# Weight streaming after the first tile: upper halves re-rounded on the Scalar engine from reloaded raw weights, lower halves fetched from DRAM into a two-slot buffer

A Trainium2 kernel in raw Bass, reviewed for correctness before it was run.

## The reference

~~~python
import jax, jax.numpy as jnp
from jax import lax
import numpy as np
D_MODEL = 1024
BATCH = 1
SEQ = 2048
DEPTH = 1
CHUNK = 64
GM_BLOCK = 128
GM_HEADS = 4
GM_HEAD_DIM = 128
GM_DIM = GM_HEADS * GM_HEAD_DIM
HG_HEADS = 4
HG_DK = 128
HG_DV = 128
HG_FDIM = HG_HEADS * HG_DK
HG_IDIM = HG_HEADS * HG_DV
N_BRANCH = 2
D_FF = 2816
CONV_W = 3
EPS = 1e-6
TINY = 1e-30
LB_MAX = 0.999
IN_SIZES = (GM_DIM, GM_DIM, HG_FDIM, HG_FDIM, HG_IDIM, HG_IDIM, N_BRANCH * D_MODEL)
IN_COLS = 2 * GM_DIM + 2 * HG_FDIM + 2 * HG_IDIM + N_BRANCH * D_MODEL
kernel_name = "hybrid_gmlp_hgrn2_convffn_trunk"
def _split_cols(z, sizes):
    outs, start = [], 0
    for s in sizes:
        outs.append(z[..., start:start + s])
        start += s
    return outs
def _rmsnorm(x, g):
    xf = x.astype(jnp.float32)
    r = lax.rsqrt(jnp.mean(xf * xf, axis=-1, keepdims=True) + EPS)
    return (xf * r).astype(x.dtype) * g
def _layernorm(x, g, b):
    xf = x.astype(jnp.float32)
    mu = jnp.mean(xf, axis=-1, keepdims=True)
    var = jnp.mean(jnp.square(xf - mu), axis=-1, keepdims=True)
    return ((xf - mu) * lax.rsqrt(var + EPS)).astype(x.dtype) * g + b
def _gmlp_branch(u, v, ln_g, ln_b, ws, bs):
    B, S, _ = v.shape
    nb = S // GM_BLOCK
    v = _layernorm(v, ln_g, ln_b)
    vb = v.reshape(B, nb, GM_BLOCK, GM_HEADS, GM_HEAD_DIM)
    pos = jnp.arange(GM_BLOCK) // CHUNK
    mask = pos[:, None] >= pos[None, :]
    w = jnp.where(mask[None], ws, 0.0).astype(v.dtype)
    mixed = jnp.einsum('hij,bnjhd->bnihd', w, vb) + bs.T[None, None, :, :, None]
    return u * mixed.reshape(B, S, GM_DIM)
def _hgrn2_chunk_step(state, inp):
    q, k, g, v = inp
    C = q.shape[2]
    G = jnp.cumsum(g, axis=2)
    causal = jnp.tril(jnp.ones((C, C), dtype=bool))[None, None, :, :, None]
    diff = G[:, :, :, None, :] - G[:, :, None, :, :]
    decay = jnp.where(causal, jnp.exp(jnp.minimum(diff, 0.0)), 0.0)
    A = jnp.einsum('bhid,bhijd,bhjd->bhij', q, decay, k)
    o = jnp.einsum('bhij,bhje->bhie', A, v) + jnp.einsum('bhid,bhde->bhie', q * jnp.exp(G), state)
    G_last = G[:, :, -1:, :]
    state = jnp.exp(G_last[:, :, 0, :])[..., None] * state + \
        jnp.einsum('bhjd,bhje->bhde', k * jnp.exp(G_last - G), v)
    return state, o
def _hgrn2_branch(q, f, i, og, lb, norm_g):
    B, S, _ = q.shape
    nc = S // CHUNK
    out_dtype = i.dtype
    qf = jax.nn.silu(q.astype(jnp.float32))
    ff = f.astype(jnp.float32)
    lb = jnp.clip(lb.astype(jnp.float32), 0.0, LB_MAX)
    forget = lb + (1.0 - lb) * jax.nn.sigmoid(ff)
    g_log = jnp.log(jnp.maximum(forget, TINY))
    k = (1.0 - lb) * jax.nn.sigmoid(-ff)
    vf = i.astype(jnp.float32)
    def to_chunks(t, d):
        return t.reshape(B, nc, CHUNK, HG_HEADS, d).transpose(1, 0, 3, 2, 4)
    xs = (to_chunks(qf, HG_DK), to_chunks(k, HG_DK), to_chunks(g_log, HG_DK), to_chunks(vf, HG_DV))
    s0 = jnp.zeros((B, HG_HEADS, HG_DK, HG_DV), jnp.float32)
    _, o = lax.scan(_hgrn2_chunk_step, s0, xs)
    o = o.transpose(1, 0, 3, 2, 4).reshape(B, S, HG_HEADS, HG_DV).astype(out_dtype)
    o = _rmsnorm(o, norm_g) * jax.nn.silu(og.reshape(B, S, HG_HEADS, HG_DV))
    return o.reshape(B, S, HG_IDIM)
def _conv_ffn(h, w_up, conv_w, conv_b, w_down):
    S = h.shape[1]
    z = h @ w_up
    zp = jnp.pad(z, ((0, 0), (CONV_W - 1, 0), (0, 0)))
    zc = conv_b + sum(zp[:, t:t + S, :] * conv_w[t] for t in range(CONV_W))
    gate, val = zc[..., :D_FF], zc[..., D_FF:]
    return (jax.nn.silu(gate) * val) @ w_down
def setup_inputs(seed: int = 0) -> dict:
    key = jax.random.key(seed)
    ks = jax.random.split(key, 20)
    f32 = jnp.float32
    def nrm(k, shape, scale):
        return jax.random.normal(k, shape, f32) * scale
    return {
        "x": nrm(ks[0], (BATCH, SEQ, D_MODEL), 1.0),
        "mix_norm": 1.0 + nrm(ks[1], (DEPTH, D_MODEL), 0.05),
        "w_in": nrm(ks[2], (DEPTH, D_MODEL, IN_COLS), D_MODEL ** -0.5),
        "gm_ln_g": 1.0 + nrm(ks[3], (DEPTH, GM_DIM), 0.05),
        "gm_ln_b": nrm(ks[4], (DEPTH, GM_DIM), 0.02),
        "gm_ws": nrm(ks[5], (DEPTH, GM_HEADS, GM_BLOCK, GM_BLOCK), GM_BLOCK ** -0.5),
        "gm_bs": 1.0 + nrm(ks[6], (DEPTH, GM_HEADS, GM_BLOCK), 0.1),
        "hg_lb_logits": nrm(ks[7], (DEPTH, HG_FDIM), 0.5),
        "hg_norm_g": 1.0 + nrm(ks[8], (DEPTH, HG_DV), 0.05),
        "w_br_gm": nrm(ks[9], (DEPTH, GM_DIM, D_MODEL), GM_DIM ** -0.5),
        "w_br_hg": nrm(ks[10], (DEPTH, HG_IDIM, D_MODEL), HG_IDIM ** -0.5),
        "w_out": nrm(ks[11], (DEPTH, D_MODEL, D_MODEL), D_MODEL ** -0.5),
        "ffn_norm": 1.0 + nrm(ks[12], (DEPTH, D_MODEL), 0.05),
        "w_up": nrm(ks[13], (DEPTH, D_MODEL, 2 * D_FF), D_MODEL ** -0.5),
        "conv_w": nrm(ks[14], (DEPTH, CONV_W, 2 * D_FF), CONV_W ** -0.5),
        "conv_b": nrm(ks[15], (DEPTH, 2 * D_FF), 0.02),
        "w_down": nrm(ks[16], (DEPTH, D_FF, D_MODEL), D_FF ** -0.5),
        "final_norm": 1.0 + nrm(ks[17], (D_MODEL,), 0.05),
    }
def reference(x, mix_norm, w_in, gm_ln_g, gm_ln_b, gm_ws, gm_bs, hg_lb_logits, hg_norm_g,
              w_br_gm, w_br_hg, w_out, ffn_norm, w_up, conv_w, conv_b, w_down, final_norm):
    p = jax.nn.softmax(hg_lb_logits.astype(jnp.float32), axis=0)
    lower_bounds = jnp.cumsum(p, axis=0) - p[0:1]
    for l in range(DEPTH):
        h = _rmsnorm(x, mix_norm[l])
        z = h @ w_in[l]
        u, v, q, f, i, og, gates = _split_cols(z, IN_SIZES)
        a = _gmlp_branch(jax.nn.gelu(u, approximate=False), jax.nn.gelu(v, approximate=False),
                         gm_ln_g[l], gm_ln_b[l], gm_ws[l], gm_bs[l])
        b = _hgrn2_branch(q, f, i, og, lower_bounds[l], hg_norm_g[l])
        gate_a, gate_b = gates[..., :D_MODEL], gates[..., D_MODEL:]
        y = jax.nn.sigmoid(gate_a) * (a @ w_br_gm[l]) + jax.nn.sigmoid(gate_b) * (b @ w_br_hg[l])
        x = x + y @ w_out[l]
        h = _rmsnorm(x, ffn_norm[l])
        x = x + _conv_ffn(h, w_up[l], conv_w[l], conv_b[l], w_down[l])
    return _rmsnorm(x, final_norm)
_drawn_inputs = setup_inputs
def setup_inputs(seed=0):
    import zlib
    import numpy as np
    out = dict(_drawn_inputs(seed))
    spreads = {}
    factors = {'gm_ln_g': 4.112,
     'gm_ln_b': 8.0,
     'hg_norm_g': 3.474,
     'conv_b': 4.232,
     'gm_bs': 2.955,
     'ffn_norm': 2.711}
    for name, (base, spread) in spreads.items():
        noise = np.random.default_rng([zlib.crc32(name.encode()), seed]).standard_normal(out[name].shape)
        drawn = base * np.exp(spread * noise) if base else spread * noise
        out[name] = __import__('jax').numpy.asarray(drawn.astype(out[name].dtype))
    for name, factor in factors.items():
        out[name] = (out[name] * factor).astype(out[name].dtype)
    return out
~~~

## The kernel before

This version passed the check below.

Parts that the change does not touch are left out, as marked.

~~~python
import concourse.bass as bass
from concourse import mybir
F32 = mybir.dt.float32
F32R = mybir.dt.float32r
U32 = mybir.dt.uint32
ACT = mybir.ActivationFunctionType
ALU = mybir.AluOpType
P = 128
D = 1024
SEQ = 2048
TT = 512
NT = SEQ // TT
NC = TT // P
KD = D // P
NH = 4
FF = 2816
KF = FF // P
EPS = 1e-6
TINY = 1e-30
LB_MAX = 0.999
LEVELS = [1, 2, 4, 8, 16, 32, 64]
GM_CHUNK = 64
WARM_UP = 17
U_TOK = 0
U_HEAD = U_TOK + KD
U_MIX = U_HEAD + 6 * NH
U_OUT = U_MIX + 2 * KD
U_UP = U_OUT + KD
U_DOWN = U_UP + 2 * KF
UNITS = U_DOWN + 3 * KD
DOWN_SPLIT = [0, 8, 15, KF]
V_BANKS = (2, 3, 0, 1)
B_TOK = 1
B_HEAD = B_TOK + 1
B_MIX = B_HEAD + 3 * NH
B_OUT = B_MIX + KD // 2
B_UP = B_OUT + KD // 2
B_DOWN = B_UP + KF
B_TILE = B_DOWN + KD // 2 - B_TOK
C_MIXN, C_FFNN, C_FINN = 0, KD, 2 * KD
C_LB = 3 * KD
C_LNG = C_LB + NH
C_HGN = C_LNG + NH
C_CW = C_HGN + 1
C_CB = C_CW + 3 * 2 * KF
N_PAR = C_CB + 2 * KF
class Steps:
# ... lines 48 to 55 left out
    def before(self, turn):
        return self.sem, turn * len(self.names) + self.head_start
def by_parity(ap):
    v = ap.rearrange("p (n a q) -> p n a q", a=2, q=P)
    return v[:, :, 0, :], v[:, :, 1, ::-1]
def parities(ap):
    v = ap.rearrange("p (a n q) -> p a n q", a=2, q=P)
    return v[:, 0, :, :], v[:, 1, :, :]
def lain(c):
    return c % 2 * (NC // 2) + c // 2
def half_of(ap, s, second):
    part, (step, width) = ap.ap
    assert step == 1
    return bass.AP(ap.tensor, ap.offset + (s if second else 0),
                   (part, (width // 2 + (-s if second else s), 2), (2 * s, width // (4 * s)), (1, s)))
def interleaved(ap, s):
    part, (step, width) = ap.ap
    assert step == 1
    return bass.AP(ap.tensor, ap.offset, (part, (s, 2), (2 * s, width // (2 * s)), (1, s)))
def blocks(ap, s):
    return ap.rearrange("p (n s) -> p n s", s=s)
def spread(ap, s):
    return ap.unsqueeze(len(ap.shape)).broadcast_to(list(ap.shape) + [s])
def build(nc, x_t, w_units, par, masks_in, ident_in, gm_wt, ln_b, gm_bs, out):
    top = [nc.sbuf_base + (-nc.sbuf_base) % 64]
    def place(name, shape, dt=F32, at=None):
        size = 4
        for n in shape[1:]:
            size *= n
        if at is None:
            at = top[0]
            top[0] += size + (-size) % 64
            assert top[0] <= nc.sbuf_usable_end, (name, top[0])
        return nc.alloc_sbuf_tensor_at(name, shape, dt, offset=at)
    def room(size):
        at = top[0]
        top[0] += size
        return at
    BLK = TT * 4
    UNIT = KD * P * 4
    at_ring = room(3 * 2 * UNIT)
    w_both = [place(f"w_both{i}", [P, 2, KD, P], F32R, at_ring + 2 * i * UNIT) for i in range(3)]
    w_hi, w_lo = ([w[:, n, :, :] for w in w_both] for n in range(2))
    raw = [place(f"raw{i}", [P, KD, P], F32, at_ring + (4 + i) * UNIT) for i in range(2)]
    h_hi = place("h_hi", [P, KD, TT], F32R)
    at_lo = room(KD * BLK)
    h_lo = place("h_lo", [P, KD, TT], F32R, at_lo)
    x_in = place("x_in", [P, KD, TT], F32, at_lo)
    at_res = room(KD * BLK)
    res = place("res", [P, KD, TT], F32, at_res)
    gate_a_head = place("gate_a_head", [P, NH, TT], F32, at_res)
    gate_b_head = place("gate_b_head", [P, NH, TT], F32, at_res + NH * BLK)
    gate_a, gate_b = ([g[:, c, :] for c in range(NH)] for g in (gate_a_head, gate_b_head))
    carry = place("carry", [P, NH, P])
    state = place("state", [P, NC, P])
    halo = place("halo", [P, (NT + 1) * 2 * KF, 2])
    params = place("params", [P, N_PAR])
    lower = place("lower", [P, 4, NH])
    masks = place("masks", [P, NC * P + len(LEVELS) * NC * P // 2], U32)
    ident = place("ident", [P, P])
    ones = place("ones", [P, P])
    ones_r = place("ones_r", [P, P], F32R)
    eps = place("eps", [P, 1])
    scratch = place("scratch", [P, 8])
# ... lines 120 to 165 left out
    SLOT = BLK + 64
    pool = room(10 * SLOT)
    def temp(name, slot, width=TT, dt=F32):
        return place(name, [P, width], dt, pool + slot * SLOT)
    sig_f, sig_nf, sig_q, sig_og = (temp(n, i) for i, n in enumerate(("sig_f", "sig_nf", "sig_q", "sig_og")))
# ... lines 171 to 183 left out
    for c in range(KD - NH):
        for n, gate in ((2 * c, gate_a), (2 * c + 1, gate_b)):
            at = pool + n * SLOT if n < 4 else late + (n - 4) * BLK
            gate.append(place(f"gate{n}", [P, TT], F32, at)[:, :])
    br_b, br_a, y_f32 = temp("br_b", 4), temp("br_a", 5), temp("y_f32", 6)
    lnb_row, bs_row = temp("lnb_row", 0), temp("bs_row", 2)
    bank = [nc.alloc_psum_tensor(f"bank{i}", [P, TT], F32) for i in range(3)]
    pair_34 = nc.alloc_psum_tensor("bank34", [P, 2, TT], F32)
    bank += [pair_34[:, n, :] for n in range(2)]
    bank += [nc.alloc_psum_tensor(f"bank{i}", [P, TT], F32) for i in range(5, 8)]
    first = pair_34[:, :, 0:3 * P].rearrange("p b (n q) -> p b n q", q=P + P // 2)
    def sem(name):
        return nc.alloc_semaphore(name)
    ones_made = sem("ones_made")
    par_in, consts_in, masks_here, res_in, out_sent = sem("par_in"), sem("consts_in"), sem("masks_here"), sem("res_in"), sem("out_sent")
    ident_here = sem("ident_here")
    x_next_in = [sem("x_next_in0"), sem("x_next_in1")]
    x_first_in = [sem(f"x_first_in{c}") for c in range(KD)]
    half_unit_in, half_hi_made = sem("half_unit_in"), sem("half_hi_made")
    back_made, sums_back = sem("back_made"), sem("sums_back")
    hx_hi_made, hx_lo_made, rms_spread = sem("hx_hi_made"), sem("hx_lo_made"), sem("rms_spread")
    raw_in = [sem("raw_in0"), sem("raw_in1")]
    hi_out = [sem("hi_out0"), sem("hi_out1")]
    lo_out = [sem("lo_out0"), sem("lo_out1")]
    both_in = [sem("both_in0"), sem("both_in1"), sem("both_in2")]
    hi_made, lo_made, unit_done = sem("hi_made"), sem("lo_made"), sem("unit_done")
    evac = [sem("evac0"), sem("evac1")]
    N_CONST = 16 * 3
    tok_act = Steps(sem("tok_act"), ["v0", "v1"] + [f"i{c}" for c in range(NC)])
    head_act = Steps(sem("head_act"), ["i_head", "sig_f", "sig_q", "sig_og", "k_tok", "o_sq", "sq_hi", "o_rms"])
    head_pe = Steps(sem("head_pe"), ["s1", "k_tok", "s2_4", "s8_16", "s32_64", "update", "o", "mix", "o_sum"])
    names = ["forget", "floor", "qp1", "qr1"]
    for s in LEVELS:
        names += [f"kc{s}" if s > 1 else "kr2", f"kl{2 * s}", f"t{2 * s}"]
    for s in LEVELS:
        names += ([f"qr{s}"] if s > 1 else []) + [f"qp{2 * s}"]
    head_dve = Steps(sem("head_dve"), ["k"] + names + [f"vh{c}" for c in range(NC)]
                     + ["m1", "m0", "m2", "m4", "m8", "m16", "m32", "m64", "st0", "st1", "st2", "st3", "st4",
                        "mix", "sq_lo", "a", "a_hi", "a_lo", "inv", "unit", "b", "b_hi", "b_lo"])
    ln_dve = Steps(sem("ln_dve"), [f"bn{c}" for c in range(NC)] + [f"ag{c}" for c in range(NC)] + ["inv"])
    ln_act = Steps(sem("ln_act"), ["std"])
    mix_dve = Steps(sem("mix_dve"), [f"{n}{j}" for j in range(2) for n in ("b", "a", "y", "y_hi", "y_lo")], 1)
    out_act = Steps(sem("out_act"), ["sq0", "hi0", "sq1", "hi1"])
    out_dve = Steps(sem("out_dve"), [f"{n}{j}" for j in range(2) for n in ("f", "sum", "lo")], 1)
    ffn_pe, ffn_act = Steps(sem("ffn_pe"), ["spread"]), Steps(sem("ffn_act"), ["sum_hi", "rms"])
    ffn_dve = Steps(sem("ffn_dve"), ["sum_lo", "inv"])
# ... lines 230 to 239 left out
    for c in range(KD):
        names += ([f"f{c + 1}"] if c + 1 < KD else []) + [f"lo{c}"]
    norm_dve = Steps(sem("norm_dve"), names)
    up_tap, up_act = Steps(sem("up_tap"), ["c0", "c1"]), Steps(sem("up_act"), ["silu", "g_hi"])
# ... lines 244 to 247 left out
    HT = TT // 2
    tokens_of = [slice(n * HT, (n + 1) * HT) for n in range(2)]
    done_act, done_dve = Steps(sem("done_act"), ["sum_hi"]), Steps(sem("done_dve"), ["sum_lo"])
    fin_pe, fin_act = Steps(sem("fin_pe"), ["spread"]), Steps(sem("fin_act"), ["rms"])
    fin_dve = Steps(sem("fin_dve"), ["inv"] + [f"o{c}" for c in range(KD)], 1)
    pro_dve, pro_act, pro_pe, pro_pool = sem("pro_dve"), sem("pro_act"), sem("pro_pe"), sem("pro_pool")
    def par_col(c, n=1):
        return params[:, c:c + n]
    def par_dyn(c, i):
        return params[:, bass.ds(c + i, 1)]
    mask_of, at = {0: masks[:, 0:TT]}, TT
    for s in LEVELS:
        mask_of[s] = masks[:, at:at + TT // 2]
        at += TT // 2
    level_masks, level_masks_in = (m.rearrange("p (n a q) -> p n a q", a=2, q=P)
                                   for m in (masks[:, TT:], masks_in[:, TT:]))
    N_MASKS = 16 * (2 + 2 * len(LEVELS))
    level_place = {64: (5, 0), 32: (5, 1), 16: (6, 0), 8: (6, 1), 4: (7, 0), 2: (7, 1)}
    def level_out(s):
        b, half = level_place[s]
        return bank[b][:, half * TT // 2:(half + 1) * TT // 2]
    w_split = nc.dram_tensor("w_split", (UNITS, P, 2, KD, P), F32R, kind="Internal").ap()
    def slot_of(t, u):
        return u % 2 if t == 0 else (t * UNITS + u - UNITS + 2) % 3
    def turn_of(t, u):
        return (t * UNITS + u - UNITS) // 3 + 1
    def weights_here(pe, t, u, lo):
        if t:
            pe.wait_ge(both_in[slot_of(t, u)], 16 * turn_of(t, u))
        else:
            pe.wait_ge(lo_made if lo else hi_made, u + 1)
    block = nc.Block()
    block.__enter__()
    @block.sync
    def _(sp):
        def load_raw(u):
            src = w_units[(u + KD // 2) % KD if u < U_HEAD else u]
            if u == 0:
                sp.dma_start(raw[0][:, 0:NC, :], src[:, 0:NC, :]).then_inc(half_unit_in, 16)
                sp.dma_start(raw[0][:, NC:KD, :], src[:, NC:KD, :]).then_inc(raw_in[0], 16)
                return
            sp.dma_start(raw[u % 2][:, :, :], src).then_inc(raw_in[u % 2], 16)
        def first_tile(u):
            s = u % 2
            sp.wait_ge(hi_made, u + 1)
            sp.dma_start(w_split[u, :, 0, :, :].bitcast(F32), w_hi[s].bitcast(F32)).then_inc(hi_out[s], 16)
            sp.wait_ge(lo_made, u + 1)
            if u + 2 < UNITS:
                load_raw(u + 2)
            sp.dma_start(w_split[u, :, 1, :, :].bitcast(F32), w_lo[s].bitcast(F32)).then_inc(lo_out[s], 16)
        def later_tile(t, u):
            g, s = t * UNITS + u - UNITS, slot_of(t, u)
            if g == 0:
                sp.wait_ge(lo_made, UNITS)
            else:
                sp.wait_ge(unit_done, UNITS + g - 2)
            if 0 < g < 3:
                for out_of in (hi_out, lo_out):
                    sp.wait_ge(out_of[s], 16 * (UNITS // 2))
            if t == 1:
                for out_of in (hi_out, lo_out):
                    sp.wait_ge(out_of[u % 2], 16 * (u // 2 + 1))
            sp.dma_start(w_both[s][:, :, :, :].bitcast(F32), w_split[u].bitcast(F32)).then_inc(both_in[s], 16)
        def load_x(tile, c):
            here = x_next_in[c // (KD // 2)] if tile else x_first_in[c]
            sp.dma_start(x_in[:, c, :], x_t[tile, :, c, :]).then_inc(here, 16)
        def load_res(t, c):
            if c == 0:
                sp.wait_ge(*mix_dve.at("a1", t * (KD // 2) + 1))
            sp.dma_start(res[:, c, :], x_t[t, :, c, :]).then_inc(res_in, 16)
        def send(turn, c):
            sp.wait_ge(*fin_dve.at(f"o{c}", turn))
            sp.dma_start(out[turn + 1, :, c, :], res[:, c, :]).then_inc(out_sent, 16)
        sp.dma_start(params[:, :], par).then_inc(par_in, 16)
        load_x(0, 0)
        load_raw(0)
        load_x(0, 1)
        load_x(0, 2)
        load_x(0, 3)
        load_raw(1)
        for c in range(4, KD):
            load_x(0, c)
        sp.dma_start(ident[:, :], ident_in).then_inc(ident_here, 16)
        consts = ((gm_w[:, :, :], gm_wt), (lnb_row[:, :], ln_b.broadcast_to([P, NH * P])),
                  (bs_row[:, :], gm_bs.broadcast_to([P, NH * P])))
        for t in range(NT):
            for u in range(UNITS):
                if t and 7 <= u < 11:
                    for c in range(2 * (u - 7), 2 * (u - 7) + 2):
# ... lines 337 to 340 left out
                if t and U_MIX + 12 <= u < U_MIX + 12 + KD:
                    load_res(t, u - U_MIX - 12)
                if t + 1 < NT and U_DOWN + 3 <= u < U_DOWN + 7:
                    if u == U_DOWN + 3:
                        sp.wait_ge(unit_done, t * UNITS + U_DOWN)
                    for c in range(2 * (u - U_DOWN - 3), 2 * (u - U_DOWN - 3) + 2):
                        load_x(t + 1, c)
                if t == 0:
                    first_tile(u)
                    if 2 <= u < 5:
                        sp.dma_start(consts[u - 2][0], consts[u - 2][1]).then_inc(consts_in, 16)
                    if u == 5:
                        sp.dma_start(masks[:, 0:TT], masks_in[:, 0:TT]).then_inc(masks_here, 16)
                        sp.dma_start(level_masks[:, :, 0, :], level_masks_in[:, :, 0, :]).then_inc(masks_here, 16)
                    if u == 6:
                        for n, s in enumerate(LEVELS):
                            sp.dma_start(level_masks[s:P, n, 1, :], level_masks_in[0:P - s, n, 1, :]).then_inc(masks_here, 16)
                            sp.dma_start(level_masks[0:s, n, 1, :], level_masks_in[s:2 * s, n, 1, :]).then_inc(masks_here, 16)
                else:
                    later_tile(t, u)
        for n in range(2):
            for c in range(KD):
                sp.wait_ge(last_out, n * KD + c + 1)
                sp.dma_start(out[NT, :, c, tokens_of[n]], res[:, c, tokens_of[n]]).then_inc(out_sent, 16)
        sp.wait_ge(out_sent, 16 * (NT + 1) * KD)
    @block.gpsimd
    def _(po):
        po.memset(carry[:, :, :], 0.0).then_inc(pro_pool, 1)
        po.memset(halo[:, 0:2 * KF, :], 0.0).then_inc(pro_pool, 1)
        for u in range(UNITS):
            j = u % 2
            if u == 8:
                po.wait_ge(consts_in, N_CONST)
                po.wait_ge(lo_made, 8)
                po.memset(gm_w[GM_CHUNK:P, :, 0:GM_CHUNK], 0.0).then_inc(pro_pool, 1)
                po.wait_ge(pro_pool, 3)
            if U_HEAD + 2 <= u < U_MIX + 2 or U_UP + 2 <= u < U_DOWN + 2:
                continue
            if u in (U_MIX + 2, U_DOWN + 2):
                po.wait_ge(lo_made, u)
            po.wait_ge(hi_made, u + 1)
            if u >= 2:
                po.wait_ge(lo_out[j], 16 * (u // 2))
            po.tensor_tensor(w_lo[j], raw[j][:, :, :], w_hi[j].bitcast(F32), ALU.subtract).then_inc(lo_made, 1)
    @block.scalar
    def _(act):
        def unit_behind(t, u, i=0):
            u += i
            act.wait_ge(unit_done, t * UNITS + u + 1)
            if t or u + 2 >= UNITS:
                return
            slot = u % 2
            act.wait_ge(raw_in[slot], 16 * (u // 2 + 2))
            act.wait_ge(hi_out[slot], 16 * (u // 2 + 1))
            act.activation(w_hi[slot], raw[slot][:, :, :], ACT.Copy).then_inc(hi_made, 1)
        def pre_square(turn, c):
            if turn and c % (KD // 2) == 0:
                act.wait_ge(x_next_in[c // (KD // 2)], turn * 16 * (KD // 2))
            if c >= 2:
                act.wait_ge(*pre_dve.before(turn * KD + c - 1))
            act.activation(h_f32[c % 2][:, :], x_in[:, c, :], ACT.Square).then_inc(*pre_act.did("sq"))
        def norm_rms(turn):
            if turn == 0:
                act.wait_ge(first_ssq, 1)
                act.activation(tok_n[:, 0, :], bank[5][:, 0:NC + 2], ACT.Sqrt, bias=eps[:, 0:1],
                               scale=1.0 / D).then_inc(*norm_act.did("rms"))
                return
            act.wait_ge(*norm_pe.at("spread", turn))
            act.activation(rms_next[:, :], bank[7][:, :], ACT.Sqrt, bias=eps[:, 0:1],
                           scale=1.0 / D).then_inc(*norm_act.did("rms"))
        def norm_hi(turn, a, b):
            for c in range(a, b):
                act.wait_ge(*norm_dve.at(f"f{c}", turn))
                act.activation(h_hi[:, c, :], h_f32[c % 2][:, :], ACT.Copy).then_inc(*norm_act.did(f"hi{c}"))
        act.wait_ge(pro_dve, 2)
        act.activation(lower[:, 1, :], lower[:, 0, :], ACT.Exp).then_inc(pro_act, 1)
        for j in range(2):
            act.sem_inc(evac[j], 1)
        def first_hi(c):
            act.wait_ge(x_first_in[c], 16)
            act.activation(hx_hi[:, c, :], x_in[:, c, :], ACT.Copy, scale=par_col(C_MIXN + c)).then_inc(hx_hi_made, 1)
        def first_weights(j):
            act.wait_ge(raw_in[j], 16)
            act.activation(w_hi[j], raw[j][:, :, :], ACT.Copy).then_inc(hi_made, 1)
        first_hi(0)
        act.wait_ge(half_unit_in, 16)
        act.activation(w_hi[0][:, 0:NC, :], raw[0][:, 0:NC, :], ACT.Copy).then_inc(half_hi_made, 1)
        act.wait_ge(raw_in[0], 16)
        act.activation(w_hi[0][:, NC:KD, :], raw[0][:, NC:KD, :], ACT.Copy).then_inc(hi_made, 1)
        first_hi(1)
        for c in range(2):
# ... lines 432 to 443 left out
        for t in range(0, NT):
            if t:
                act.wait_ge(*res_dve.before(t * KD))
                act.activation(r_hi[:, :], sum_r[:, :], ACT.Copy).then_inc(*done_act.did("sum_hi"))
            for u in range(4):
                unit_behind(t, U_TOK + u)
                if u == 0 and t:
                    final_rms(t - 1)
                if t == 0:
# ... lines 453 to 462 left out
                    if u == 3:
                        act.wait_ge(*norm_pe.at("spread", 0))
                        act.activation(rms_first[:, :], bank[7][:, :], ACT.Copy).then_inc(rms_spread, 1)
                        act.wait_ge(*norm_dve.at("inv", 0))
            def by_rms(c):
# ... lines 468 to 481 left out
            for h in range(0, NH):
# ... lines 483 to 485 left out
                act.activation(blocks(i_head[:, :], P), i_tok[:, :, bass.ts(h, P)],
                               ACT.Copy).then_inc(*head_act.did("i_head"))
                unit_behind(t, U_HEAD, u)
                act.activation(sig_f[:, :], bank[0][:, :], ACT.Sigmoid).then_inc(*head_act.did("sig_f"))
# ... lines 490 to 500 left out
                act.wait_ge(*head_pe.at("k_tok", it))
                act.activation(k_tok[:, :], bank[2][:, :], ACT.Copy).then_inc(*head_act.did("k_tok"))
                unit_behind(t, U_HEAD + 5, u)
                act.activation(u_act[:, h, :], bank[1][:, :], ACT.Gelu).then_inc(evac[1], 1)
                act.wait_ge(*head_pe.at("o", it))
                act.activation(head_o[:, :], bank[4][:, :], ACT.Square).then_inc(*head_act.did("o_sq"))
                act.wait_ge(*head_act.at("o_sq", it))
                act.activation(sq_hi[:, :], head_o[:, :], ACT.Copy).then_inc(*head_act.did("sq_hi"))
                act.wait_ge(*head_pe.at("o_sum", it))
                act.activation(head_o[:, :], bank[5][:, :], ACT.Sqrt, bias=eps[:, 0:1],
# ... lines 511 to 518 left out
            for p in range(0, KD // 2):
                it = t * (KD // 2) + p
                for j in range(2):
# ... lines 522 to 529 left out
                    act.wait_ge(*out_dve.at(f"f{j}", it))
                    act.activation(h_hi[:, p * 2 + j, :], h_f32[j][:, :], ACT.Copy).then_inc(*out_act.did(f"hi{j}"))
            act.wait_ge(*out_dve.before((t + 1) * (KD // 2)))
            act.activation(r_hi[:, :], sum_r[:, :], ACT.Copy).then_inc(*ffn_act.did("sum_hi"))
            unit_behind(t, U_UP)
            act.wait_ge(*ffn_pe.at("spread", t))
# ... lines 536 to 542 left out
                               scale=par_col(C_CW + 4 * KF + f + j * KF)).then_inc(*up_tap.did(f"c{j}"))
            def silu_of(f):
                act.wait_ge(*up_dve.at("e0", t * KF + f))
                act.activation(silu[:, :], conv[0][:, :], ACT.Silu).then_inc(*up_act.did("silu"))
            def g_upper(f):
                act.wait_ge(*up_dve.at("g", t * KF + f))
                act.activation(g_hi[:, f, :], g_f32[:, :], ACT.Copy).then_inc(*up_act.did("g_hi"))
            for f in range(KF):
                if f:
                    unit_behind(t, U_UP, f * 2)
                    silu_of(f - 1)
                last_tap(f, 0)
                if f:
                    g_upper(f - 1)
                unit_behind(t, U_UP + 1, f * 2)
                last_tap(f, 1)
            silu_of(KF - 1)
            g_upper(KF - 1)
            for p in range(KD // 2):
                for j in range(2):
                    if (t, p, j) == (NT - 1, KD // 2 - 1, 1):
                        continue
                    for part in range(3):
                        unit_behind(t, U_DOWN + 6 * p + 3 * j + part)
                        if t + 1 == NT:
                            continue
                        if p == 1 and part < 2:
                            for c in range(4 * j + 2 * part, 4 * j + 2 * part + 2):
                                pre_square(t + 1, c)
                        if p == 1 and j == 1 and part == 2:
                            act.wait_ge(*pre_dve.before((t + 1) * KD + KD))
                            act.activation(n_hi[:, :], sum_n[:, :], ACT.Copy).then_inc(*next_act.did("sum_hi"))
                        if (p, j) in ((2, 1), (3, 0)) and part < 2:
                            norm_hi(t + 1, 4 * (p - 2) + 2 * part, 4 * (p - 2) + 2 * part + 2)
                    c = 2 * p + j
                    act.wait_ge(evac[j], t * B_TILE + (B_DOWN + p + 1))
                    act.wait_ge(*res_dve.before(t * KD + c))
                    act.activation(sq_r[:, :], res[:, c, :], ACT.Square).then_inc(*res_act.did("sq"))
                    if c == 4 and t + 1 < NT:
                        norm_rms(t + 1)
        act.wait_ge(*res_dve.before(NT * KD - 1))
        for n in range(2):
            act.wait_ge(last_add, n + 1)
# ... lines 586 to 590 left out
    def _(dve):
# ... lines 592 to 606 left out
        def norm_parts(turn, src, col, a, b):
            def whole(c):
                if c == 0 and turn == 0:
                    dve.wait_ge(rms_spread, 1)
                else:
                    dve.wait_ge(*norm_dve.at(f"lo{c - 2}" if c > 1 else "inv", turn))
                dve.scalar_tensor_tensor(out=h_f32[c % 2][:, :], in0=src[:, c, :], scalar=par_col(col + c),
                                         in1=rms_next[:, :] if turn else rms_first[:, :], op0=ALU.mult,
# ... lines 615 to 617 left out
            for c in range(a, b):
# ... lines 619 to 621 left out
                dve.tensor_tensor(h_lo[:, c, :], h_f32[c % 2][:, :], h_hi[:, c, :].bitcast(F32),
                                  ALU.subtract).then_inc(*norm_dve.did(f"lo{c}"))
        for steps in (mix_dve, out_dve, res_dve, pre_dve, fin_dve):
            dve.sem_inc(steps.sem, steps.head_start)
# ... lines 626 to 644 left out
        def first_lo(c):
            dve.wait_ge(hx_hi_made, c + 1)
            dve.scalar_tensor_tensor(out=hx_lo[:, c, :], in0=x_in[:, c, :], scalar=par_col(C_MIXN + c),
                                     in1=hx_hi[:, c, :].bitcast(F32), op0=ALU.mult,
                                     op1=ALU.subtract).then_inc(hx_lo_made, 1)
        def backwards(hi, lo):
            for dst, src in ((back_hi, hi), (back_lo, lo)):
                v = src[:, :, :].bitcast(F32).rearrange("p k (n a q) -> p k n a q", a=2, q=P)
# ... lines 653 to 666 left out
        def final_out(turn):
            dve.wait_ge(*done_act.at("sum_hi", turn))
            dve.tensor_tensor(r_lo[:, :], sum_r[:, :], r_hi[:, :].bitcast(F32), ALU.subtract).then_inc(*done_dve.did("sum_lo"))
            dve.wait_ge(*norm_dve.at(f"lo{KD - 1}", turn + 1))
            backwards(h_hi, h_lo)
            dve.wait_ge(*fin_act.at("rms", turn))
# ... lines 673 to 678 left out
        for t in range(0, NT):
# ... lines 680 to 701 left out
            def weights_lo(u):
                if t:
                    return
                dve.wait_ge(lo_made, u)
                dve.wait_ge(hi_made, u + 1)
                dve.wait_ge(lo_out[u % 2], 16 * (u // 2))
                dve.tensor_tensor(w_lo[u % 2], raw[u % 2][:, :, :], w_hi[u % 2].bitcast(F32),
                                  ALU.subtract).then_inc(lo_made, 1)
            for h in range(0, NH):
                it = t * NH + h
# ... lines 712 to 735 left out
                then("qp1")
                def pairs(ap):
                    return ap.rearrange("p a (n q) s -> p a n (q s)", n=2)
                q_first = q_right1.rearrange("p (a n) q -> p a n q", a=2)
# ... lines 740 to 841 left out
            for c in range(KD):
# ... lines 843 to 845 left out
                if c >= NH:
                    dve.wait_ge(evac[1], t * B_TILE + (B_MIX + c - NH + 1))
                dve.wait_ge(unit_done, t * UNITS + (U_MIX + 4 * p + 2 + j + 1))
                dve.tensor_tensor(br_b[:, :], gate_b[c], bank[4 + j][:, :],
                                  ALU.mult).then_inc(*mix_dve.did(f"b{j}"))
# ... lines 851 to 860 left out
            for p in range(0, KD // 2):
# ... lines 862 to 864 left out
                for j in range(2):
                    c = p * 2 + j
                    dve.wait_ge(unit_done, t * UNITS + p * 2 + (U_OUT + j + 1))
                    dve.tensor_tensor(res[:, c, :], res[:, c, :], bank[j][:, :], ALU.add).then_inc(evac[j], 1)
                    dve.wait_ge(evac[j], t * B_TILE + p + (B_OUT + 1))
# ... lines 870 to 877 left out
                    dve.tensor_tensor(h_lo[:, c, :], h_f32[j][:, :], h_hi[:, c, :].bitcast(F32),
                                      ALU.subtract).then_inc(*out_dve.did(f"lo{j}"))
            dve.wait_ge(*out_dve.before((t + 1) * (KD // 2)))
            dve.wait_ge(*ffn_act.at("sum_hi", t))
# ... lines 882 to 884 left out
            def column(f, j):
                it, col = t * KF + f, t * (2 * KF) + f + j * KF
                dve.wait_ge(unit_done, t * UNITS + f * 2 + (U_UP + j + 1))
                dve.wait_ge(*ffn_dve.at("inv", t))
                if it:
# ... lines 890 to 933 left out
            for p in range(KD // 2):
# ... lines 935 to 938 left out
                for j in range(2):
# ... lines 940 to 947 left out
                    if (t, c) == (NT - 1, KD - 1):
                        continue
                    dve.wait_ge(unit_done, t * UNITS + (U_DOWN + 3 * c + 3))
                    dve.tensor_tensor(res[:, c, :], res[:, c, :], bank[j][:, :], ALU.add).then_inc(evac[j], 1)
                    dve.wait_ge(*res_act.at("sq", t * KD + c))
# ... lines 953 to 970 left out
        last_added(0)
        last_inverse(0)
        last_columns(0, 0, 4)
        last_added(1)
        last_columns(0, 4, 6)
        last_inverse(1)
        last_columns(0, 6, 8)
        last_columns(1, 0, 8)
    @block.tensor
    def _(pe):
        def products(t, u, i, dst, rhs_hi, rhs_lo, n, first=True, last=True, off=0, ready=None, done=True,
                     within=None, of=None):
            u += i
            slot = slot_of(t, u)
            if ready is None:
                weights_here(pe, t, u, False)
                for k in range(n):
                    pe.matmul(dst, w_hi[slot][:, off + k, :], rhs_hi(k), start=first and k == 0, stop=False)
                    pe.matmul(dst, w_hi[slot][:, off + k, :], rhs_lo(k), start=False, stop=False)
                    if within and k == n // 2 - 1:
                        within(of)
                if not t:
                    weights_here(pe, t, u, True)
                for k in range(n):
                    mm = pe.matmul(dst, w_lo[slot][:, off + k, :], rhs_hi(k), start=False, stop=last and k == n - 1)
            else:
                weights_here(pe, t, u, True)
                for k in range(n):
                    pe.wait_ge(*ready[0](k))
                    pe.matmul(dst, w_hi[slot][:, off + k, :], rhs_hi(k), start=first and k == 0, stop=False)
                    pe.matmul(dst, w_lo[slot][:, off + k, :], rhs_hi(k), start=False, stop=False)
                    pe.wait_ge(*ready[1](k))
                    mm = pe.matmul(dst, w_hi[slot][:, off + k, :], rhs_lo(k), start=False, stop=last and k == n - 1)
            if done:
                mm.then_inc(unit_done, 1)
        def from_h(t, u, i, b, uses, ready=None, to=None, within=None, of=None):
            pe.wait_ge(evac[b], uses)
            products(t, u, i, bank[b if to is None else to][:, :], lambda k: h_hi[:, k, :], lambda k: h_lo[:, k, :], KD, ready=ready,
                     within=within, of=of)
        def token_sums(dst, sums):
            for c in range(NC):
                mm = pe.matmul(dst[:, c:c + 1], sums[:, c * P:(c + 1) * P], ones[:, 0:1], start=True, stop=True)
            return mm
        def norm_spread(dst, diag, made, pe_steps):
            pe.wait_ge(made, 1)
            pe.matmul(dst[:, :], ones[:, :], diag[:, :], start=True, stop=True).then_inc(*pe_steps.did("spread"))
        def sums_spread(dst, hi, lo, made, pe_steps):
            pe.wait_ge(*made)
            pe.matmul(dst[:, :], ones_r[:, :], hi[:, :], start=True, stop=False)
            pe.matmul(dst[:, :], ones_r[:, :], lo[:, :], start=False, stop=True).then_inc(*pe_steps.did("spread"))
        def columns(whole, back, k, c, is_v):
            if is_v:
                return whole[:, k, c * P:(c + 1) * P]
            return back[:, k, c - NC // 2, :] if c >= NC // 2 else whole[:, k, 2 * c * P:(2 * c + 1) * P]
        def for_tokens(t, n, dst, is_v):
            u, slot = U_TOK + n, slot_of(t, U_TOK + n)
            n %= 4
            weights_here(pe, t, u, True)
            if not is_v:
                pe.wait_ge(back_made, 2 * t + 2)
            for k in range(2 * n, 2 * n + 2):
                cols = slice((k % 2) * NC, (k % 2 + 1) * NC)
                w = [w_hi[slot][:, cols, :], w_lo[slot][:, cols, :]]
                if is_v:
                    pe.wait_ge(*norm_act.at(f"hi{k}", t))
                    pe.wait_ge(*norm_dve.at(f"lo{k}", t))
                for c in range(NC):
                    hi, lo = (columns(*of, k, c, is_v) for of in ((h_hi, back_hi), (h_lo, back_lo)))
# ... lines 1039 to 1042 left out
                    mm = pe.matmul(dst[c][:, :], lo, w[0], start=False, stop=k == KD - 1)
            mm.then_inc(unit_done, 1)
        def flip(dst, src):
            for c in range(NC):
# ... lines 1047 to 1054 left out
        def for_first_tokens(n, dst, is_v):
# ... lines 1056 to 1062 left out
            for lower in range(2):
                if lower:
                    weights_here(pe, 0, U_TOK + n, True)
                for k in range(2 * n4, 2 * n4 + 2):
# ... lines 1067 to 1072 left out
                    for c in range(NC):
# ... lines 1074 to 1082 left out
                        pe.matmul(dst[c][:, :], lo, w_hi[slot][:, cols, :], start=False, stop=False)
            mm.then_inc(unit_done, 1)
        pe.wait_ge(ones_made, 1)
        for n in range(WARM_UP):
            pe.matmul(bank[7][:, 0:P], ones[:, :], ones[:, :], start=True, stop=True)
        for t in range(0, NT):
# ... lines 1089 to 1112 left out
            if t == 0:
# ... lines 1114 to 1118 left out
                pe.wait_ge(*norm_act.at(f"hi{KD - 1}", 0))
                pe.wait_ge(*norm_dve.at(f"lo{KD - 1}", 0))
            def o_sum(h):
                pe.wait_ge(*head_act.at("sq_hi", t * NH + h))
# ... lines 1123 to 1218 left out
        def last_sums(n):
            pe.wait_ge(*res_dve.before(NT * KD - 1))
            pe.wait_ge(last_sq, n + 1)
            for c in range(2):
# ... lines 1223 to 1226 left out
        def last_factors(n):
            pe.wait_ge(last_diag, n + 1)
            pe.matmul(bank[6 + n][:, 0:HT], ones[:, :], diag_r[:, tokens_of[n]], start=True, stop=True).then_inc(last_spread, 1)
        pe.wait_ge(evac[1], (NT - 1) * B_TILE + (B_DOWN + KD // 2 - 1))
        for n in range(2):
            for part in range(3):
# ... lines 1233 to 1250 left out
_ORDER = ("x_t", "w_units", "par", "masks_in", "ident_in", "gm_wt", "ln_b", "gm_bs")
# ... lines 1252 to 1292 left out
def _masks():
    import numpy as np
    j = np.arange(P)[:, None]
    parts = [np.tile(j == np.arange(P)[None], (1, NC))]
    for s in LEVELS:
        i = np.arange(P // 2)[None]
        parts.append(np.tile((j // (2 * s) == i // s) & (j % (2 * s) < s), (1, NC)))
    return np.concatenate(parts, axis=1).astype(np.uint32)
def kernel(**inputs):
# ... lines 1302 to 1324 left out
    args = [nc.dram_tensor(n, arrays[n].shape, mybir.dt.from_np(arrays[n].dtype), kind="ExternalInput").ap()
            for n in _ORDER]
    out = nc.dram_tensor("out", (NT + 1, P, KD, TT), F32, kind="ExternalOutput").ap()
# ... lines 1328 to 1332 left out
~~~

## The change

The first tile no longer writes the rounded upper halves of the weights to DRAM; only the lower halves go to `w_lower`. In later tiles the sync queue reloads each raw unit and its lower half, and the Scalar engine makes the upper half again with the same Copy it uses in tile 0. The three-slot ring `w_both` becomes two slots each of `w_hi`, `w_lo` and `raw` for every tile. The last three units must be resident together, so the final one gets a third slot inside `h_hi`, which is idle by then.

~~~diff
--- before.py
+++ after.py
@@ -93,10 +93,10 @@
         return at
     BLK = TT * 4
     UNIT = KD * P * 4
     at_ring = room(3 * 2 * UNIT)
-    w_both = [place(f"w_both{i}", [P, 2, KD, P], F32R, at_ring + 2 * i * UNIT) for i in range(3)]
-    w_hi, w_lo = ([w[:, n, :, :] for w in w_both] for n in range(2))
+    w_hi = [place(f"w_hi{i}", [P, KD, P], F32R, at_ring + i * UNIT)[:, :, :] for i in range(2)]
+    w_lo = [place(f"w_lo{i}", [P, KD, P], F32R, at_ring + (2 + i) * UNIT)[:, :, :] for i in range(2)]
     raw = [place(f"raw{i}", [P, KD, P], F32, at_ring + (4 + i) * UNIT) for i in range(2)]
     h_hi = place("h_hi", [P, KD, TT], F32R)
     at_lo = room(KD * BLK)
     h_lo = place("h_lo", [P, KD, TT], F32R, at_lo)
@@ -202,11 +202,10 @@
     half_unit_in, half_hi_made = sem("half_unit_in"), sem("half_hi_made")
     back_made, sums_back = sem("back_made"), sem("sums_back")
     hx_hi_made, hx_lo_made, rms_spread = sem("hx_hi_made"), sem("hx_lo_made"), sem("rms_spread")
     raw_in = [sem("raw_in0"), sem("raw_in1")]
-    hi_out = [sem("hi_out0"), sem("hi_out1")]
     lo_out = [sem("lo_out0"), sem("lo_out1")]
-    both_in = [sem("both_in0"), sem("both_in1"), sem("both_in2")]
+    lo_in = [sem("lo_in0"), sem("lo_in1")]
     hi_made, lo_made, unit_done = sem("hi_made"), sem("lo_made"), sem("unit_done")
     evac = [sem("evac0"), sem("evac1")]
     N_CONST = 16 * 3
     tok_act = Steps(sem("tok_act"), ["v0", "v1"] + [f"i{c}" for c in range(NC)])
@@ -265,50 +264,48 @@
     level_place = {64: (5, 0), 32: (5, 1), 16: (6, 0), 8: (6, 1), 4: (7, 0), 2: (7, 1)}
     def level_out(s):
         b, half = level_place[s]
         return bank[b][:, half * TT // 2:(half + 1) * TT // 2]
-    w_split = nc.dram_tensor("w_split", (UNITS, P, 2, KD, P), F32R, kind="Internal").ap()
+    w_lower = nc.dram_tensor("w_lower", (UNITS, P, KD, P), F32R, kind="Internal").ap()
     def slot_of(t, u):
-        return u % 2 if t == 0 else (t * UNITS + u - UNITS + 2) % 3
-    def turn_of(t, u):
-        return (t * UNITS + u - UNITS) // 3 + 1
+        return 2 if (t, u) == (NT - 1, UNITS - 1) else u % 2
+    for n, w in enumerate((w_hi, w_lo)):
+        w.append(h_hi[:, 2 * n:2 * n + 2, :].rearrange("p a (b q) -> p (a b) q", q=P))
     def weights_here(pe, t, u, lo):
-        if t:
-            pe.wait_ge(both_in[slot_of(t, u)], 16 * turn_of(t, u))
-        else:
+        if t == 0:
             pe.wait_ge(lo_made if lo else hi_made, u + 1)
+            return
+        pe.wait_ge(hi_made, t * UNITS + u + 1)
+        if lo:
+            pe.wait_ge(lo_in[u % 2], 16 * ((t - 1) * (UNITS // 2) + u // 2 + 1))
     block = nc.Block()
     block.__enter__()
     @block.sync
     def _(sp):
-        def load_raw(u):
+        def load_raw(n):
+            u = n % UNITS
             src = w_units[(u + KD // 2) % KD if u < U_HEAD else u]
-            if u == 0:
+            if n == 0:
                 sp.dma_start(raw[0][:, 0:NC, :], src[:, 0:NC, :]).then_inc(half_unit_in, 16)
                 sp.dma_start(raw[0][:, NC:KD, :], src[:, NC:KD, :]).then_inc(raw_in[0], 16)
                 return
             sp.dma_start(raw[u % 2][:, :, :], src).then_inc(raw_in[u % 2], 16)
         def first_tile(u):
             s = u % 2
-            sp.wait_ge(hi_made, u + 1)
-            sp.dma_start(w_split[u, :, 0, :, :].bitcast(F32), w_hi[s].bitcast(F32)).then_inc(hi_out[s], 16)
             sp.wait_ge(lo_made, u + 1)
-            if u + 2 < UNITS:
-                load_raw(u + 2)
-            sp.dma_start(w_split[u, :, 1, :, :].bitcast(F32), w_lo[s].bitcast(F32)).then_inc(lo_out[s], 16)
+            load_raw(u + 2)
+            sp.dma_start(w_lower[u].bitcast(F32), w_lo[s].bitcast(F32)).then_inc(lo_out[s], 16)
         def later_tile(t, u):
-            g, s = t * UNITS + u - UNITS, slot_of(t, u)
-            if g == 0:
-                sp.wait_ge(lo_made, UNITS)
-            else:
-                sp.wait_ge(unit_done, UNITS + g - 2)
-            if 0 < g < 3:
-                for out_of in (hi_out, lo_out):
-                    sp.wait_ge(out_of[s], 16 * (UNITS // 2))
+            n, s = t * UNITS + u, u % 2
+            sp.wait_ge(unit_done, n - 1 if n + 1 < NT * UNITS else n - 2)
             if t == 1:
-                for out_of in (hi_out, lo_out):
-                    sp.wait_ge(out_of[u % 2], 16 * (u // 2 + 1))
-            sp.dma_start(w_both[s][:, :, :, :].bitcast(F32), w_split[u].bitcast(F32)).then_inc(both_in[s], 16)
+                sp.wait_ge(lo_out[s], 16 * (u // 2 + 1))
+                if u < 2:
+                    sp.wait_ge(lo_out[s], 16 * (UNITS // 2))
+            sp.dma_start(w_lo[slot_of(t, u)].bitcast(F32), w_lower[u].bitcast(F32)).then_inc(lo_in[s], 16)
+            if n + 2 < NT * UNITS:
+                sp.wait_ge(hi_made, n + 1)
+                load_raw(n + 2)
         def load_x(tile, c):
             here = x_next_in[c // (KD // 2)] if tile else x_first_in[c]
             sp.dma_start(x_in[:, c, :], x_t[tile, :, c, :]).then_inc(here, 16)
         def load_res(t, c):
@@ -384,16 +381,15 @@
             po.tensor_tensor(w_lo[j], raw[j][:, :, :], w_hi[j].bitcast(F32), ALU.subtract).then_inc(lo_made, 1)
     @block.scalar
     def _(act):
         def unit_behind(t, u, i=0):
-            u += i
-            act.wait_ge(unit_done, t * UNITS + u + 1)
-            if t or u + 2 >= UNITS:
-                return
-            slot = u % 2
-            act.wait_ge(raw_in[slot], 16 * (u // 2 + 2))
-            act.wait_ge(hi_out[slot], 16 * (u // 2 + 1))
-            act.activation(w_hi[slot], raw[slot][:, :, :], ACT.Copy).then_inc(hi_made, 1)
+            n = t * UNITS + u + i
+            act.wait_ge(unit_done, n + 1)
+            upper(n + 2)
+        def upper(n):
+            if n < NT * UNITS:
+                act.wait_ge(raw_in[n % 2], 16 * (n // 2 + 1))
+                act.activation(w_hi[slot_of(*divmod(n, UNITS))], raw[n % 2][:, :, :], ACT.Copy).then_inc(hi_made, 1)
         def pre_square(turn, c):
             if turn and c % (KD // 2) == 0:
                 act.wait_ge(x_next_in[c // (KD // 2)], turn * 16 * (KD // 2))
             if c >= 2:
@@ -560,8 +556,9 @@
             g_upper(KF - 1)
             for p in range(KD // 2):
                 for j in range(2):
                     if (t, p, j) == (NT - 1, KD // 2 - 1, 1):
+                        upper(NT * UNITS - 1)
                         continue
                     for part in range(3):
                         unit_behind(t, U_DOWN + 6 * p + 3 * j + part)
                         if t + 1 == NT:
@@ -988,10 +985,9 @@
                     pe.matmul(dst, w_hi[slot][:, off + k, :], rhs_hi(k), start=first and k == 0, stop=False)
                     pe.matmul(dst, w_hi[slot][:, off + k, :], rhs_lo(k), start=False, stop=False)
                     if within and k == n // 2 - 1:
                         within(of)
-                if not t:
-                    weights_here(pe, t, u, True)
+                weights_here(pe, t, u, True)
                 for k in range(n):
                     mm = pe.matmul(dst, w_lo[slot][:, off + k, :], rhs_hi(k), start=False, stop=last and k == n - 1)
             else:
                 weights_here(pe, t, u, True)
~~~

## The check

The check is the build for the chip, then a run in the instruction-level simulator with its race detector on. The run must end, and the outputs must be finite and agree with the reference within bounds. The ways it can end:

A. it passes
B. a data race: two accesses to the same memory (SBUF, PSUM or DRAM) that nothing orders, a PSUM bank conflict among them
C. a semaphore race: a wait that different increments can meet, or an increment or clear that is not ordered with a wait and can change what the wait sees
D. deadlock or hang: instructions wait on each other for ever, whether the build finds the cycle, the simulator stops, or the run times out
E. NaN or inf turns up in an output or on the way
F. wrong values: finite, but they differ from the reference by more than the check allows
G. a read of memory that was never written or still holds another tile's data, or an access out of bounds
H. the build refuses the kernel: no space, an operand or instruction that the hardware rules do not allow, or a check of the builder such as low-precision accumulation
I. the chip stops the program with an error

## The review, before the run

Sizes: UNITS = 124 (U_HEAD 8, U_MIX 32, U_OUT 48, U_UP 56, U_DOWN 100) and NT·UNITS = 496. UNITS is even, so n % 2 equals u % 2.

**raw.** `load_raw(n + 2)` follows `sp.wait_ge(hi_made, n + 1)` in later tiles and `lo_made >= u + 1` in tile 0. Every earlier reader of the slot is finished by then. Load n brings `raw_in[n % 2]` to 16·(n//2 + 1), which is what `upper` waits for. `upper` for n has passed that wait before load n+2 is issued, so only one load per semaphore is in flight. Safe.

**w_hi.** `upper(n + 2)` runs after `unit_done >= n + 1`, so the PE has left the slot. In tile 0 that also implies `lo_made`, so the subtract has read the slot. Dropping `hi_out` is safe because nothing sends `w_hi` out any more.

**hi_made count.** The last ordinary call is `unit_behind` for unit 492, which makes 494. The explicit `upper(NT * UNITS - 1)` makes 495. The total is 496 if every unit gets one call per tile. Tile 0 already needed that order; hidden ACT lines could differ for t > 0.

**w_lower.** Tile 1 waits `lo_out[s] >= 16 * (u // 2 + 1)`. Units 0 and 1 also wait for all 62 stores of their parity. DRAM write before read is ordered, and so is the reuse of `w_lo`.

**Third slot.** `h_hi[:, 0:2, :]` and `h_hi[:, 2:4, :]` are 4096 bytes per partition each, one unit, and the merge `p a (b q) -> p (a b) q` is regular. ACT and SP both get there after 493 units are done, long past the up phase. `norm_hi` does not run in the last tile. Safe.

**Deadlock.** Later tiles now have tile 0's chain: unit n needs the upper half made behind unit n−2. The sends at u = 7..10 come before `later_tile(u)`, as they did before. `final_rms` after unit 0 needs a PE spread no later than unit 2; the visible ACT order suggests this, but the PE lines are hidden.

**lo_in, ordinary units.** Lower load n is issued after unit n−2 is done, and unit n−2 had already waited for its own load on that semaphore. One transfer is in flight per semaphore.

**lo_in, the end.** This is the place to trust least. There are three data slots but two semaphores. The tail on SP runs:
- n = 493 (u = 121): wait `unit_done >= 492`, load `w_lo[1]`, signal `lo_in[1]`; then wait `hi_made >= 494` and load raw 495.
- n = 494: wait `unit_done >= 493`, load `w_lo[0]`, signal `lo_in[0]`.
- n = 495 (u = 123): the special case `n - 2` again gives `unit_done >= 493`; load `w_lo[2]`, signal `lo_in[1]`.

Nothing between the issues of 493 and 495 shows that load 493 has landed. `hi_made >= 494` depends on the raw load and unit 491. `unit_done >= 493` says only that unit 492 finished, and unit 492 used `lo_in[0]`. Loads 493 and 495 can therefore both be in flight on `lo_in[1]`.

For unit 493, `weights_here` waits for 16·(2·62 + 60 + 1) = 16·185 = 2960. The semaphore is known to hold 184·16 = 2944. The missing 16 can come from load 493, from load 495, or from a mixture. The PE could then read `w_lo[1]` before its bytes arrive.

Sharing the SP queue is no cure. The Trainium skill's "DMA: Bandwidth & Descriptors" page says completion is not FIFO per issuing engine and asks for one semaphore per in-flight slot. The old ring had three `both_in` for three slots. The kernel elsewhere keeps DMA semaphores apart (`x_first_in` per chunk, `half_unit_in` beside `raw_in`). The detector should object even if simulated timing lands 493 first.

**Numerics.** The same Copy of the same raw data gives the same upper half. Later tiles use identical values.

Chances: A 15%, B 7%, C 67%, D 6%, E 0.5%, F 1%, G 1.5%, H 1.5%, I 0.5%.

Forecast: C.

## The result

The version failed with a semaphore race.

~~~text
SemaphoreRace: SP (I-2294) increments semaphore 129:lo_in1 from 2960 to 2976 and is not ordered after PE (I-26901)'s wait for it >= 2960, which can be met by SP (I-2288) (incremented it to 2960) and also by this update: on hardware the wait may pass after either.
~~~

## The repair

A later version passed the same check. Against the failing version:

~~~diff
--- before.py
+++ after.py
@@ -198,19 +198,19 @@
     par_in, consts_in, masks_here, res_in, out_sent = sem("par_in"), sem("consts_in"), sem("masks_here"), sem("res_in"), sem("out_sent")
     ident_here = sem("ident_here")
     x_next_in = [sem("x_next_in0"), sem("x_next_in1")]
     x_first_in = [sem(f"x_first_in{c}") for c in range(KD)]
     half_unit_in, half_hi_made = sem("half_unit_in"), sem("half_hi_made")
     back_made, sums_back = sem("back_made"), sem("sums_back")
     hx_hi_made, hx_lo_made, rms_spread = sem("hx_hi_made"), sem("hx_lo_made"), sem("rms_spread")
     raw_in = [sem("raw_in0"), sem("raw_in1")]
     lo_out = [sem("lo_out0"), sem("lo_out1")]
-    lo_in = [sem("lo_in0"), sem("lo_in1")]
+    lo_in = [sem("lo_in0"), sem("lo_in1"), sem("last_lo_in")]
     hi_made, lo_made, unit_done = sem("hi_made"), sem("lo_made"), sem("unit_done")
     evac = [sem("evac0"), sem("evac1")]
     N_CONST = 16 * 3
     tok_act = Steps(sem("tok_act"), ["v0", "v1"] + [f"i{c}" for c in range(NC)])
     head_act = Steps(sem("head_act"), ["i_head", "sig_f", "sig_q", "sig_og", "k_tok", "o_sq", "sq_hi", "o_rms"])
     head_pe = Steps(sem("head_pe"), ["s1", "k_tok", "s2_4", "s8_16", "s32_64", "update", "o", "mix", "o_sum"])
     names = ["forget", "floor", "qp1", "qr1"]
     for s in LEVELS:
         names += [f"kc{s}" if s > 1 else "kr2", f"kl{2 * s}", f"t{2 * s}"]
@@ -270,19 +270,20 @@
         return 2 if (t, u) == (NT - 1, UNITS - 1) else u % 2
     for n, w in enumerate((w_hi, w_lo)):
         w.append(h_hi[:, 2 * n:2 * n + 2, :].rearrange("p a (b q) -> p (a b) q", q=P))
     def weights_here(pe, t, u, lo):
         if t == 0:
             pe.wait_ge(lo_made if lo else hi_made, u + 1)
             return
         pe.wait_ge(hi_made, t * UNITS + u + 1)
         if lo:
-            pe.wait_ge(lo_in[u % 2], 16 * ((t - 1) * (UNITS // 2) + u // 2 + 1))
+            slot = slot_of(t, u)
+            pe.wait_ge(lo_in[slot], 16 * ((t - 1) * (UNITS // 2) + u // 2 + 1 if slot < 2 else 1))
     block = nc.Block()
     block.__enter__()
     @block.sync
     def _(sp):
         def load_raw(n):
             u = n % UNITS
             src = w_units[(u + KD // 2) % KD if u < U_HEAD else u]
             if n == 0:
                 sp.dma_start(raw[0][:, 0:NC, :], src[:, 0:NC, :]).then_inc(half_unit_in, 16)
@@ -295,19 +296,19 @@
             load_raw(u + 2)
             sp.dma_start(w_lower[u].bitcast(F32), w_lo[s].bitcast(F32)).then_inc(lo_out[s], 16)
         def later_tile(t, u):
             n, s = t * UNITS + u, u % 2
             sp.wait_ge(unit_done, n - 1 if n + 1 < NT * UNITS else n - 2)
             if t == 1:
                 sp.wait_ge(lo_out[s], 16 * (u // 2 + 1))
                 if u < 2:
                     sp.wait_ge(lo_out[s], 16 * (UNITS // 2))
-            sp.dma_start(w_lo[slot_of(t, u)].bitcast(F32), w_lower[u].bitcast(F32)).then_inc(lo_in[s], 16)
+            sp.dma_start(w_lo[slot_of(t, u)].bitcast(F32), w_lower[u].bitcast(F32)).then_inc(lo_in[slot_of(t, u)], 16)
             if n + 2 < NT * UNITS:
                 sp.wait_ge(hi_made, n + 1)
                 load_raw(n + 2)
         def load_x(tile, c):
             here = x_next_in[c // (KD // 2)] if tile else x_first_in[c]
             sp.dma_start(x_in[:, c, :], x_t[tile, :, c, :]).then_inc(here, 16)
         def load_res(t, c):
             if c == 0:
                 sp.wait_ge(*mix_dve.at("a1", t * (KD // 2) + 1))
~~~

## Which parts matter

Each of these was run through the same check:

- only the part of the repair at lines 207 to 207 (from `lo_in = [sem("lo_in0"), sem("lo_in1")]`) of the failing version: failed with a semaphore race, as before
- only the part of the repair at lines 279 to 279 (from `pe.wait_ge(lo_in[u % 2], 16 * ((t - 1) * (UNITS // 2) + u // 2 + 1))`) of the failing version: was refused by the build ("IndexError: list index out of range /   line 1325, in kernel: build(nc, *args, out) /   line 977, in build: @block.tensor")
- only the part of the repair at lines 304 to 304 (from `sp.dma_start(w_lo[slot_of(t, u)].bitcast(F32), w_lower[u].bitcast(F32)`) of the failing version: was refused by the build ("IndexError: list index out of range /   line 1324, in kernel: build(nc, *args, out) /   line 282, in build: @block.sync")
- the repair without its part at lines 207 to 207 (from `lo_in = [sem("lo_in0"), sem("lo_in1")]`) of the failing version: was refused by the build ("IndexError: list index out of range /   line 1325, in kernel: build(nc, *args, out) /   line 283, in build: @block.sync")
- the repair without its part at lines 279 to 279 (from `pe.wait_ge(lo_in[u % 2], 16 * ((t - 1) * (UNITS // 2) + u // 2 + 1))`) of the failing version: deadlocked ("DeadlockException: Deadlock detected! / simulate(): machine quiescent with 57 timeline(s) still parked — deadlock: /   core 0 I-12199: parked on SemWait { wait: SyncWait { sync_type: semaphore, id: 166, ant_name: Some("half_done"), wait_mode: sem_ge_imm, wait_value: Some(1), wait_reg: None }, receive_overhead_ns: 7 }")
- the repair without its part at lines 304 to 304 (from `sp.dma_start(w_lo[slot_of(t, u)].bitcast(F32), w_lower[u].bitcast(F32)`) of the failing version: failed with a semaphore race, as before

## Why

**The fault.** The lower halves of the last three units need three places but report on two semaphores. `slot_of` returns 2 for the very last unit, so its data goes to `w_lo[2]`. The increment stays on parity: `.then_inc(lo_in[s], 16)` with `s = u % 2`. Units 493 (u = 121) and 495 (u = 123) of tile 3 therefore both signal `lo_in[1]`.

For ordinary units this is sound. Load n is issued after `unit_done >= n - 1`. Unit n−2 is then finished, and it had already waited for its own load on the same semaphore. The last unit departs from that rule: `n - 1 if n + 1 < NT * UNITS else n - 2` gives 493 for n = 495. That value shows unit 492 finished and says nothing about unit 493.

**The numbers.** Tiles 1 and 2 have 62 odd units each, and tile 3 has 60 before u = 121. That is 184 loads, or 2944. Load 493 raises `lo_in1` to 2960 and load 495 raises it to 2976. Unit 493's wait is 16·(2·62 + 60 + 1) = 2960.

The values 2960 and 2976 are those in the message: I-2288 is load 493, I-2294 is load 495, and I-26901 is a PE wait for unit 493. In SP's program a wait and a transfer for raw 495, for lower 494 and for lower 495 follow load 493. That is six instructions, which fits 2288 to 2294 if the numbers run consecutively.

No edge leads from the PE's wait to the issue of load 495. While both loads are open, the wait can pass on some increments of each.

**The repair.** All three of its lines are needed, and none is unrelated.
- Line 207 adds `last_lo_in`. Alone it leaves the race, because nothing uses the new semaphore.
- Line 304 moves the increment to `lo_in[slot_of(t, u)]`. With line 207 alone beside it, the run deadlocks. The PE's wait for unit 495 still asks `lo_in[1]` for 16·186 = 2976, and that semaphore now stops at 2960.
- Line 279 moves the wait to `lo_in[slot]` and asks for 16 when the slot is 2. Without line 304 the race remains, since load 495 still increments `lo_in1`.
- Lines 279 and 304 without line 207 index past the list, and the build stops.

Together they cure the fault. After them 2960 is the last value of `lo_in1`, and only load 493 can complete it. Load 495 is the only increment of `last_lo_in`. Nothing is hidden from the checker, and the early load of the last unit is kept.

**Not settled.** The deadlock message names a waiter on `half_done`, whose lines are left out. The PE's wait for unit 495 stands in the final loop over halves and parts. That the `half_done` waiter is downstream of it is an inference. The runs do not show whether the failing version would have produced wrong values in simulation. Restoring `n - 1` for the last load instead was not run. It might stall, since the final loop appears to need all three units resident.

## On a chip

Yes, harm is possible on a chip: the PE could read part of `w_lo[1]` before load 493 has fully landed, and the result would be wrong with no error. This rests on the Trainium skill's "DMA: Bandwidth & Descriptors" page, where two transfers in flight on one semaphore let early engines of the second fill the count of the first, with stale partitions observed on trn2. Raw 495 and lower 494 are issued between the two loads, so some engines would have to lag well behind others; how often that happens is not shown.

## The review in hindsight

The forecast was right, in letter, place and values. The deciding step was to write out SP's tail for n = 493, 494 and 495 with real thresholds instead of trusting the rule that holds for ordinary units. "Nothing between the issues of 493 and 495 shows that load 493 has landed" leads to the missing order the tool reports, and the review's wait value of 2960 is the one in the message.

One sentence claims too much for the chip: "The missing 16 can come from load 493, from load 495, or from a mixture." Both loads span 128 partitions, so by the DMA page each uses all 16 engines of SP's row. An engine's semaphore write lands only after that engine's earlier writes. The whole 16 would therefore not come from load 495 alone. A mixture, with quick engines posting twice and slow ones not at all, is the danger. The tool's message counts as the review did, since it says the wait may pass after either update, so the forecast does not depend on this.

The other points it examined (the count of `hi_made`, the third slot inside `h_hi`, the order of `final_rms`) are closed by the repaired version, which passed with those lines unchanged.

## What to carry to other kernels

When a buffer ring filled by DMAs gains a slot, even for a single use at the end, check that the completion semaphores are chosen by slot as well, in both the increment and the wait, or that each load is issued only after the one before it on its semaphore was waited for. A rule such as "load n is issued after unit n−2" protects the n it covers, provided unit n−2 waited for its own load, so work out any `else` branch that loosens it with real numbers. For each pair of successive DMAs on one semaphore where some wait asks for the count after the first, find the edge from that wait, or from another wait for the same count, to the issue of the second. Adding the semaphore, moving the increment and moving the wait belong together: here each partial version raced, failed to build or deadlocked.
